# A change to a kernel

A Trainium2 kernel in Tile. Each change is traced through the code before it is run; then its result is given, and at the end why.

## The inputs

From the reference program:

~~~python
D_MODEL = 1024
BATCH = 1
SEQ = 256
DEPTH = 1
D_POOL = D_MODEL
POOL_GROUPS = 4
POOL_GROUP_DIM = D_POOL // POOL_GROUPS
POOL_WINDOWS = (2, 4, 8, 16)
D_MLSTM = D_MODEL
MLSTM_HEADS = 4
HEAD_DIM = D_MLSTM // MLSTM_HEADS
N_DIRS = 2
CONV_WIDTH = 5
CHUNK = 128
N_BRANCHES = 2
EPS = 1e-6
NEG_INIT = -1e30
SPLIT_SIZES = (D_POOL, D_POOL, D_MLSTM, D_MLSTM, D_MLSTM, D_MLSTM, D_MLSTM,
               2 * N_DIRS * MLSTM_HEADS, D_MODEL, D_MODEL)
D_IN = 2 * D_POOL + 5 * D_MLSTM + 2 * N_DIRS * MLSTM_HEADS + N_BRANCHES * D_MODEL
DEPTH_2 = 2
NORM_EPS = 1e-6
ROPE_THETA = 10000.0
Q_BLOCK = 128
A_HEADS = 8
A_HEAD_DIM = 64
IDX_HEADS = 8
IDX_DIM = 64
DSA_TOPK_MAX = 256
B_HEADS = 8
B_HEAD_DIM = 64
MOBA_BLOCK = 256
MOBA_TOPK = 3
MOBA_Q_CHUNK = 16
EVEN_IN_COLS = int(sum(EVEN_COLS))
EVEN_SPLITS = tuple(int(c) for c in np.cumsum(EVEN_COLS)[:-1])
EVEN_OUT_COLS = A_HEADS * A_HEAD_DIM + B_HEADS * B_HEAD_DIM
C_HEADS = 16
C_NOPE = 64
C_ROPE = 32
C_V = 64
def setup_inputs(seed=0):
    out = dict(first_inputs(seed))
    for name, value in second_inputs(seed + 1).items():
        if name != "x":
            out[name + "_2"] = value
    return out
def setup_inputs(seed=0):
    import zlib
    import numpy as np
    out = dict(_drawn_inputs(seed))
    spreads = {}
    factors = {'conv_qk_b': 6.537,
     'b_igate': 8.0,
     'attn_norm_2': 3.763,
     'ffn_norm_2': 8.0,
     'final_norm_2': 2.863,
     'mla_q_norm_2': 8.0,
     'mla_kv_norm_2': 8.0,
     'peer_w_q_2': 3.795,
     'peer_sub_keys_2': 3.802,
     'peer_u_2': 4.185,
     'peer_v_2': 3.783}
    for name, (base, spread) in spreads.items():
        noise = np.random.default_rng([zlib.crc32(name.encode()), seed]).standard_normal(out[name].shape)
        drawn = base * np.exp(spread * noise) if base else spread * noise
        out[name] = __import__('jax').numpy.asarray(drawn.astype(out[name].dtype))
    for name, factor in factors.items():
        out[name] = (out[name] * factor).astype(out[name].dtype)
    return out
~~~

## The kernel

This version passes the check below. Parts that the changes do not touch are left out, as marked.

~~~python
import math
from contextlib import ExitStack
import numpy as np
import concourse.bass as bass
import concourse.tile as tile
from concourse import mybir
import concourse._compat as _compat
def _quiet(msg, *args, **kwargs):
    pass
_compat.warn_once_per_call_stack = _quiet
_compat.log.warn_once_per_call_stack = _quiet
try:
# ... lines 13 to 21 left out
AF = mybir.ActivationFunctionType
OP = mybir.AluOpType
AX = mybir.AxisListType
PSUM = bass.MemoryType.PSUM
S = 256
D = 1024
KT = 8
EPS = 1e-6
NEG = -1e30
# ... lines 31 to 36 stand in the diff
    ("mlstm_g", 8), ("merge_b", 16), ("norm_post", 8), ("attn0", 8), ("attn1", 8),
    ("ffn0", 8), ("ffn1", 8), ("final", 8), ("q_norm", 6), ("kv_norm", 2), ("inv64", 1),
    ("inv32", 1), ("sgn64", 1), ("sgn32", 1), ("pick", 2),
]
VEC_AT = {}
_n = 0
for _name, _w in VEC_COLS:
    VEC_AT[_name] = (_n, _w)
    _n += _w
NVEC = _n
def _drain(gen):
    for _ in gen:
        pass
class Filler:
# ... lines 51 to 54 left out
    def add(self, gen):
        self.gens.append(gen)
    def run(self, budget, after=None):
        if after is not None:
            with self.tc.issue_after(after):
                self.run(budget)
            return
        self.credit += budget
        while self.gens and self.credit > 0:
            try:
                self.credit -= next(self.gens[0])
            except StopIteration:
                self.gens.pop(0)
        if not self.gens:
            self.credit = 0.0
    def drain(self):
        while self.gens:
            _drain(self.gens.pop(0))
        self.credit = 0.0
class Stream:
    def __init__(self, net, aps, on_pool, ahead=2, loads=4):
        self.net = net
        self.aps = aps
        self.on_pool = on_pool
# ... lines 79 to 83 left out
    def load(self):
        n = self.net
        ap = self.aps[len(self.raw)]
        t = n.wraw.tile([128, 1024], F32, name="wraw", bufs=self.loads)
        t = t[:, :ap.shape[1]]
        n.nc.sync.dma_start(t, ap)
        self.raw.append(t)
    def _split(self):
# ... lines 92 to 97 left out
        hi = n.wpart.tile([128, 1024], F32R, name="whi")[:, :w]
        lo = n.wpart.tile([128, 1024], F32R, name="wlo")[:, :w]
        n.nc.scalar.activation(hi, r, AF.Copy)
        eng = n.nc.gpsimd if j in self.on_pool else n.nc.vector
        i = eng.tensor_tensor(lo, r, hi.bitcast(F32), op=OP.subtract)
        if j not in self.on_pool:
            self.last = i.ins
        self.raw[j] = True
        self.parts.append((hi, lo))
# ... lines 107 to 120 left out
class Norm:
# ... lines 122 to 129 left out
        first = self.ss is None
# ... lines 131 to 134 left out
    def split(self, i, x):
        n = self.net
        hi, lo = (t[:, i, :] for t in self.parts)
        g = n.vec(self.gain, i)
        return (n.nc.scalar.activation(hi, x, AF.Copy, scale=g),
                n.nc.vector.scalar_tensor_tensor(lo, x, g, hi.bitcast(F32), op0=OP.mult, op1=OP.subtract))
    def square(self, i, x):
# ... lines 142 to 144 left out
        if e == len(self.acc) and i < self.k - self.direct:
            self.acc.append(n.const.tile([128, S], F32, name=f"nacc{e}", bufs=1))
# ... lines 147 to 162 left out
    def add(self, i, x):
        if self.parts:
            self.split(i, x)
        self.square(i, x)
    def rows(self, pool, mul=None):
# ... lines 168 to 178 left out
        nc.gpsimd.tensor_tensor(r, v, n.half, op=OP.pow)
# ... lines 180 to 182 left out
class Net:
    def __init__(self, ctx, tc, a):
# ... lines 185 to 187 left out
        pool = lambda name, bufs, **k: ctx.enter_context(tc.tile_pool(name=name, bufs=bufs, **k))
        self.const = pool("const", 1)
        self.wraw = pool("wraw", 4)
        self.wpart = pool("wpart", 3)
        self.psum = pool("psum", 1, space=PSUM)
        c = self.const
        self.half = c.tile([128, 2], F32, name="half")
        table = c.tile([128, 2], F32, name="table")
# ... lines 196 to 202 stand in the diff
        self.load_x(0)
        cg = c.tile([128, 256], F32, name="cg")
        nc.gpsimd.dma_start(cg, a["cg"])
        self.ident = cg[:, 0:128]
        self.iota = cg[:, 128:256]
        self.ones = c.tile([128, 128], F32, name="ones")
        nc.gpsimd.memset(self.ones, 1.0)
        nc.vector.tensor_copy(self.identb, self.ident)
        nc.gpsimd.memset(self.half, -0.5)
        self.iota2 = c.tile([128, 128, 2], F16, name="iota2")
        nc.vector.tensor_copy(self.iota2, self.iota[:, :, None].to_broadcast([128, 128, 2]))
        self.rope = {}
        self.t2 = 6
# ... lines 216 to 221 stand in the diff
    def vec(self, name, i=None):
        o, w = VEC_AT[name]
        if i is None:
            return self.vecs[:, o:o + w]
        return self.vecs[:, o + i:o + i + 1]
    def ps(self, tag, bufs=1):
        return self.psum.tile([128, 512], F32, name="ps_" + tag, tag=tag, bufs=bufs)
    def mm_ps(self):
        return self.ps("mm", 2)
# ... lines 231 to 236 left out
    def follow(self, i):
        if self.spun is not None:
            self.order([self.spun, i])
            self.spun = None
        self.last_mm = i
    def spin(self, n, bank="b3"):
        t = self.ps(bank)
        last = self.last_mm
# ... lines 245 to 249 left out
        self.spun = last
# ... lines 251 to 258 left out
    def split(self, hi, lo, src, scale=None):
        nc = self.nc
        if scale is None:
            nc.scalar.activation(hi, src, AF.Copy)
            nc.vector.tensor_tensor(lo, src, hi.bitcast(F32), op=OP.subtract)
        else:
            nc.scalar.activation(hi, src, AF.Copy, scale=scale)
            nc.vector.scalar_tensor_tensor(lo, src, scale, hi.bitcast(F32), op0=OP.mult, op1=OP.subtract)
    def lin(self, out, w, act, k=KT, by_k=None):
        wh, wl = w
        ah, al = act
        if by_k:
            for i in by_k:
                self.mm(out, wh[:, i, :], ah[:, i, :], i == by_k[0], False)
                self.mm(out, wh[:, i, :], al[:, i, :], False, False)
                self.mm(out, wl[:, i, :], ah[:, i, :], False, i == by_k[-1])
            return
        for i in range(k):
            self.mm(out, wh[:, i, :], ah[:, i, :], i == 0, False)
            self.mm(out, wh[:, i, :], al[:, i, :], False, False)
        for i in range(k):
            self.mm(out, wl[:, i, :], ah[:, i, :], False, i == k - 1)
    def unit(self, stream, k=KT):
        h, l = stream.next()
        r = lambda t: t.rearrange("p (k m) -> p k m", k=k)
        return r(h), r(l)
# ... lines 285 to 289 left out
    def tok(self, outs, w, act, k0, first, last, n=512):
# ... lines 291 to 293 left out
        for i in range(kk):
            for c, out in enumerate(outs):
# ... lines 296 to 299 left out
    def spread(self, pool, r):
        rb = self.aux()
        for c in range(2):
            self.mm(rb[:, c * 128:(c + 1) * 128], r[:, c:c + 1].to_broadcast([128, 128]), self.ident, c == 0, c == 1)
        return rb[:, :S]
    def renorm(self, pool, g, rb, parts, **kw):
        full = pool.tile([128, KT, S], F32, name="nt", **kw)
        for i in range(KT):
            t = full[:, i, :]
            self.nc.vector.scalar_tensor_tensor(t, self.x[:, i, :], self.vec(g, i), rb, op0=OP.mult, op1=OP.mult)
            self.split(parts[0][:, i, :], parts[1][:, i, :], t)
    def rope_tables(self, q, dim, after=None):
        nc = self.nc
        with self.tc.tile_pool(name="ropew", bufs=1) as p:
# ... lines 314 to 318 left out
            nc.vector.tensor_scalar(ang, posf, self.vec(f"inv{dim}", 0), None, op0=OP.mult)
            tabs = []
            for shift in (0.25, 0.0):
# ... lines 322 to 327 left out
                parts.append(2 * math.pi - sum(parts))
# ... lines 329 to 339 left out
                tabs.append(t)
            nc.vector.tensor_scalar(tabs[1], tabs[1], self.vec(f"sgn{dim}", 0), None, op0=OP.mult)
        return tabs
    def rope_scaled(self, q, tabs, rb, dim):
        self.rope[dim] = []
        for i, t in enumerate(tabs):
            o = q.tile([128, S], F32, name=f"ropes{dim}_{i}", bufs=2)
            self.nc.vector.tensor_tensor(o, t, rb, op=OP.mult)
# ... lines 348 to 353 stand in the diff
        selrow = c1[:64, 0:1024].rearrange("p (r m) -> p r m", r=8)
        cnt = c1[:, 1024:2048].rearrange("p (g t) -> p g t", g=4)
        maskb = p.tile([128, 2, 512], BF, name="maskb")
        selc = p.tile([128, 8, 64], F32R, name="selc")
        rows = [0, 1, 2, 3, 32, 33, 34, 35]
        nc.gpsimd.memset(selc.bitcast(F32), 0.0)
        for i, r in enumerate(rows):
            nc.gpsimd.memset(selc[:, i, r:r + 1].bitcast(F32), 1.0)
        hbm = p.tile([128, 16], F32, name="hbm")
        nc.vector.tensor_scalar(hbm, self.vec("merge_b"), 0.5, None, op0=OP.mult)
        h = self.xg
        st.prime()
        nrm = Norm(self, p, KT, D, "norm_pre", h, engines=("pool", "vector"))
        acts = [nrm.split(i, self.x[:, i, :])[0] for i in range(KT)]
# ... lines 368 to 374 stand in the diff
        wh, wl = self.unit(st)
        ps = self.ps("b2")
        for q in range(2):
            o = ps[:64, q * S:(q + 1) * S]
            s = slice(q * 64, q * 64 + 64)
            self.lin(o, (wh[:, :, s], wl[:, :, s]), h)
        LI, F, E, R, T, S2, X1, FL = (g[:, i, :] for i in range(8))
        LF, A, B, M, NM = F, E, R, T, S2
        for i, t in enumerate((LI, F)):
            nc.vector.tensor_tensor(t, ps[:64, i * S:(i + 1) * S], rb[:64], op=OP.mult)
            nc.vector.tensor_scalar(t, t, self.vec("gate_b", i)[:64], None, op0=OP.add)
        aT = p.tile([128, 2, 64], F32, name="aT")
        def gate_math():
            nc.scalar.activation(E, F, AF.Abs)
            nc.scalar.activation(E, E, AF.Exp, scale=-1.0)
            nc.vector.tensor_scalar(R, E, 2.0, None, op0=OP.add)
            nc.vector.reciprocal(R, R)
            yield 1
            nc.vector.tensor_tensor(T, E, R, op=OP.mult)
            nc.vector.tensor_tensor(S2, T, T, op=OP.mult)
            nc.vector.tensor_scalar(X1, S2, 1.0 / 15, None, op0=OP.mult)
            for c in (13, 11, 9):
                nc.vector.scalar_tensor_tensor(X1, X1, 1.0 / c, S2, op0=OP.add, op1=OP.mult)
            yield 1
            for c in (7, 5, 3):
                nc.vector.scalar_tensor_tensor(X1, X1, 1.0 / c, S2, op0=OP.add, op1=OP.mult)
            nc.vector.scalar_tensor_tensor(X1, X1, 1.0, T, op0=OP.add, op1=OP.mult)
            nc.vector.tensor_scalar(LF, F, 0.0, None, op0=OP.min)
            nc.vector.scalar_tensor_tensor(LF, X1, -2.0, LF, op0=OP.mult, op1=OP.add)
            yield 1
            fw, bw = slice(0, 32), slice(32, 64)
            nc.vector.tensor_tensor_scan(B[fw], ones[fw], LF[fw], 0.0, op0=OP.mult, op1=OP.add)
            nc.vector.tensor_tensor_scan(B[bw, ::-1], ones[bw], LF[bw, ::-1], 0.0, op0=OP.mult, op1=OP.add)
            nc.vector.tensor_tensor(A, LI, B, op=OP.subtract)
            nc.vector.tensor_tensor_scan(M[fw], ones[fw], A[fw], NEG, op0=OP.mult, op1=OP.max)
            nc.vector.tensor_tensor_scan(M[bw, ::-1], ones[bw], A[bw, ::-1], NEG, op0=OP.mult, op1=OP.max)
            yield 1
            nc.vector.scalar_tensor_tensor(X1, B, -1.0, M, op0=OP.mult, op1=OP.subtract)
            nc.scalar.activation(FL, X1, AF.Exp)
            nc.vector.tensor_scalar(NM, M, -1.0, None, op0=OP.mult)
            pt = self.aux()
            for c in range(2):
                self.tr(pt[:, c * 64:(c + 1) * 64], A[:, c * 128:(c + 1) * 128])
# ... lines 418 to 459 stand in the diff
            if u == 3:
# ... lines 461 to 470 stand in the diff
            def sa(i):
                hd, d = divmod(i, 2)
                if d == 0:
                    kq[hd] = self.ps("b0" if hd % 2 == 0 else "b1")
                    for sc in range(2):
                        o = kq[hd][:, sc * S:(sc + 1) * S]
                        s = slice(sc * 128, (sc + 1) * 128)
                        n = 0
# ... lines 479 to 485 left out
                for sc in range(2):
                    self.mm(E[:, sc * S:(sc + 1) * S], selrow[:, d * 4 + hd, :], NM, False, True)
                r = rows[d * 4 + hd]
                Dm[i] = p.tile([128, 2, S], F32, name="Dm", tag="t2", bufs=self.t2)
                for sc in range(2):
                    nc.scalar.activation(Dm[i][:, sc, :], E[:, sc * S:(sc + 1) * S], AF.Exp,
                                         bias=aT[:, sc, r:r + 1])
            def sb(i):
                hd, d = divmod(i, 2)
# ... lines 495 to 499 left out
                self.split(ph, pl, Pf)
                Pm[i] = (ph, pl)
            def sc_(i):
                hd, d = divmod(i, 2)
                ph, pl = Pm[i]
                o = self.ps("b2")
                for e in range(2):
                    s = slice(hd * 256 + e * 128, hd * 256 + (e + 1) * 128)
                    n = 0
                    for sc in range(2):
                        for vv, pp in ((vH, ph), (vH, pl), (vL, ph)):
                            self.mm(o[:, e * S:(e + 1) * S], vv[:, sc, s], pp[:, sc, :], n == 0, n == 5)
                            n += 1
                for sc in range(2):
                    for pp in (ph, pl):
                        self.mm(den[:64, :S], selc[:, d * 4 + hd, :], pp[:, sc, :],
                                i == 0 and sc == 0 and pp is ph, i == 7)
                nc.scalar.activation(num[d][:, hd].rearrange("p a b -> p (a b)"), o, AF.Copy)
# ... lines 518 to 522 left out
        hb = num[0].rearrange("p h e t -> p (h e) t")
        hrd = LI
        ob = b8("s10", F32)
        yb = (b8("s2", F32R), b8("s3", F32R))
        def finish():
# ... lines 528 to 530 left out
            ss = self.ps("b0")
            yield 1
            for hd in range(4):
                rb = self.aux()
                for d in range(2):
                    self.mm(rb[:, d * S:(d + 1) * S], selrow[:, d * 4 + hd, :], hrd, True, True)
                for d in range(2):
                    nc.vector.tensor_tensor(num[d][:, hd], num[d][:, hd],
                                            rb[:, None, d * S:(d + 1) * S].to_broadcast([128, 2, S]), op=OP.mult)
                hh = hb[:, 2 * hd:2 * hd + 2, :]
                nc.vector.tensor_tensor(hh, num[0][:, hd], num[1][:, hd], op=OP.add)
# ... lines 542 to 551 left out
            nc.gpsimd.tensor_tensor(r, v, self.half[:, 0:1].to_broadcast([128, 8]), op=OP.pow)
            yield 1
            for hd in range(4):
                rb = self.spread(p, r[:, 2 * hd:2 * hd + 2])
                for e in range(2):
                    m = 2 * hd + e
                    nc.vector.scalar_tensor_tensor(hb[:, m, :], hb[:, m, :], self.vec("mlstm_g", m), rb,
                                                   op0=OP.mult, op1=OP.mult)
                s = slice(2 * hd, 2 * hd + 2)
# ... lines 561 to 566 stand in the diff
            nc.scalar.activation(th, ps, AF.Tanh, scale=0.5)
            nc.vector.scalar_tensor_tensor(dst, th, 1.0, ps, op0=OP.add, op1=OP.mult)
        def cols(n, f):
            for m in range(n):
                w = self.unit(st)
# ... lines 572 to 578 stand in the diff
            nc.scalar.activation(th, ps, AF.Tanh, scale=0.5)
            nc.vector.scalar_tensor_tensor(ob[:, m, :], th, 1.0, ob[:, m, :], op0=OP.add, op1=OP.mult)
        cols(8, gate_o)
        fill.add(finish())
        upad = p.tile([128, 2, S + 16], F32, name="upad")
        nc.gpsimd.memset(upad[:, :, 0:8], 0.0)
        nc.gpsimd.memset(upad[:, :, S + 8:], 0.0)
        pooled = {}
        def pool_split(g):
            ph = p.tile([128, 2, S], F32R, name="plh", tag="ph", bufs=2)
            pl = p.tile([128, 2, S], F32R, name="pll", tag="pl", bufs=2)
            self.split(ph, pl, pooled[g])
            pooled[g] = (ph, pl)
        def pool_in(m, ps):
            g, j = divmod(m, 2)
# ... lines 594 to 597 left out
            src, lo, hi = upad, 0, S + 16
            for lv in range(g + 1):
                dst = p.tile([128, 2, S + 16], F32, name="win", bufs=2)
                a, b = (1, 0) if lv == 0 else (n // 2, n // 2)
                l2, h2 = lo + a, hi - b
                nc.gpsimd.tensor_tensor(dst[:, :, l2:h2], src[:, :, l2 - a:h2 - a], src[:, :, l2 + b:h2 + b],
                                        op=OP.add)
                src, lo, hi = dst, l2, h2
                n *= 2
            pf = p.tile([128, 2, S], F32, name="pf", bufs=3)
            nc.gpsimd.tensor_tensor(pf, src[:, :, 8:S + 8], cnt[:, g:g + 1, :].to_broadcast([128, 2, S]),
                                    op=OP.mult)
            nc.gpsimd.tensor_tensor(pf, pf, upad[:, :, 8:S + 8], op=OP.subtract)
            pooled[g] = pf
            if g >= 2:
                pool_split(g - 2)
        cols(8, pool_in)
        tg = [b8("s6", F32), b8("s7", F32)]
        for br in range(2):
# ... lines 617 to 623 stand in the diff
            for j, w in enumerate(self.units4(st)):
                m = u * 4 + j
                ps = self.ps(f"b{j}")[:, :S]
                self.lin(ps, w, pooled[m // 2], 2)
                t = p.tile([128, S], F32, name="cy", bufs=2)
                nc.vector.scalar_tensor_tensor(t, ps, self.vec("pool_scale", m), za[:, m, :],
                                               op0=OP.mult, op1=OP.mult)
                self.split(ya[0][:, m, :], ya[1][:, m, :], t, 0.5)
            if u == 0:
                pool_split(2)
                pool_split(3)
        for m in range(8):
            w = self.unit(st)
# ... lines 637 to 642 stand in the diff
            ps = self.mm_ps()[:, :S]
            self.lin(ps, w, ya)
            nc.vector.scalar_tensor_tensor(tg[0][:, m, :], tg[0][:, m, :], 1.0, ps, op0=OP.add, op1=OP.mult)
            nc.vector.tensor_tensor(tg[1][:, m, :], tg[1][:, m, :], tg[0][:, m, :], op=OP.add)
            self.split(mg[0][:, m, :], mg[1][:, m, :], tg[1][:, m, :], 0.5)
        o = b8("s10", F32)
        post = Norm(self, p, KT, D, engines=("pool", "vector"))
        for m in range(8):
            w = self.unit(st)
            ps = self.mm_ps()[:, :S]
            self.lin(ps, w, mg)
            nc.scalar.activation(o[:, m, :], ps, AF.Copy, scale=self.vec("norm_post", m))
            post.square(m, ps)
        self.spin(5)
        rb = self.spread(p, post.rows(p))
        self.spin(6)
        rbs = p.tile([128, S], F32, name="rbs2", tag="rbs")
        nc.scalar.activation(rbs, rb, AF.Copy)
        nxt = Norm(self, p, KT, D, "attn0", self.xg, b8("s2", F32), ("vector", "pool"), direct=0)
        ups, his, los = {}, [], []
        for m in range(8):
            pool = m in (2, 4, 7)
            eng = nc.gpsimd if pool else nc.vector
            ups[m] = [eng.tensor_tensor(o[:, m, :], o[:, m, :], rbs if pool else rb, op=OP.mult),
                      eng.tensor_tensor(self.x[:, m, :], self.x[:, m, :], o[:, m, :], op=OP.add)]
            hi, lo = nxt.split(m, self.x[:, m, :])
            his.append(hi)
            los.append(lo)
        self.order([i for m in (2, 4, 7) for i in ups[m]])
        self.order(ups[0] + ups[1] + los[:1] + ups[3] + los[1:3] + ups[5] + los[3:4] + ups[6] + los[4:])
        for m in range(8):
            his.append(nxt.square(m, self.x[:, m, :]))
        self.order(his)
        return nxt
    def enter(self, p, gain):
        nxt = Norm(self, p, KT, D, gain, self.xg)
# ... lines 679 to 704 left out
    def roped(self, st, p, h, k, dsts, dim, perm, fill=None):
        prev = None
        for dst in dsts:
            w = self.unit(st, k)
            ps = self.mm_ps()[:, :S]
            self.lin(ps, w, h, k)
# ... lines 711 to 714 left out
            if fill is not None:
                fill.run(1)
        self.rope_end(p, *prev, dim, perm)
    def attend(self, p, heads, score, parts, mask, vof, scale, dst, base, spin=0, diag=True):
# ... lines 719 to 723 left out
        def sa(i):
# ... lines 725 to 729 left out
            ps = [self.mm_ps() if i % 4 >= 2 else self.ps(f"b{q}") for q in range(2)]
# ... lines 731 to 733 left out
            for part in range(parts):
                for j in range(2):
                    for q in range(2):
                        seq.append(score(v[q][:, j, :nk], part, pair(hp + q)[j], c, nk, part == parts - 1))
            self.order(seq)
            for q in range(2):
# ... lines 740 to 742 left out
                nc.vector.tensor_scalar(mx, mx, -scale, None, op0=OP.mult)
                e = Pt[i + q] = p.tile([128, 2, S], F32, name="aP", bufs=4)
                for j in range(2):
                    hd = pair(hp + q)[j]
                    nc.scalar.activation(e[:, j, :nk], t[:, j, :], AF.Exp, bias=mx[:, j:j + 1], scale=scale,
# ... lines 748 to 762 left out
        def sc(i):
# ... lines 764 to 783 left out
        def sd(i):
# ... lines 785 to 793 left out
            self.split(dst[0][:, k0:k0 + 4, s], dst[1][:, k0:k0 + 4, s],
                       ps.rearrange("p (m q) -> p m q", m=4))
        n = len(tasks)
        for step in range(n + 5):
            for f, lag in ((sd, 5), (sc, 3), (sb, 2), (sa, 0)):
# ... lines 799 to 802 left out
    def out_proj(self, st, act, nxt, by_k):
        for m in range(8):
            w = self.unit(st)
            ps = (self.mm_ps() if m % 4 < 2 else self.ps(f"b{m % 4 - 2}"))[:, :S]
            self.lin(ps, w, act, by_k=by_k)
# ... lines 808 to 810 left out
    def even(self, st, p, nrm):
        nc = self.nc
        b8 = lambda tag, dt: p.tile([128, KT, S], dt, name=tag, tag=tag)
        self.t2 = 4
        perm, causal, tri = self.att_consts(p)
        h = self.xg
        r = nrm.rows(p)
        self.rope_scaled(p, self.rope_tables(p, 64), self.spread(p, r), 64)
        fill = Filler()
# ... lines 820 to 822 left out
        ps = self.ps("b2")[:, :S]
        self.lin(ps, self.unit(st), h)
# ... lines 825 to 828 left out
        ps = self.aux()
        for c in range(2):
            self.tr(ps[:, c * 128:c * 128 + 72], vw[:72, c * 128:(c + 1) * 128])
        for c in range(2):
            o = ps[:, c * 128:c * 128 + 72]
            nc.scalar.activation(va[:, c, :], o[:, :64], AF.Copy, scale=r[:, c:c + 1])
            nc.scalar.activation(iw[:, c, :], o[:, 64:72], AF.Copy, scale=r[:, c:c + 1])
        self.roped(st, p, h, KT, [ik] + iq, 64, perm)
# ... lines 837 to 840 left out
        def index():
            for c in range(2):
                nk = 128 * (c + 1)
                acc = work[c][:, :nk]
                for qd in range(2):
                    ps = [self.ps(f"b{q}").rearrange("p (j n) -> p j n", j=2)[:, :, :nk] for q in range(2)]
                    seq = []
                    for j in range(2):
                        for q in range(2):
                            b = slice(q * 64, q * 64 + 64)
                            seq.append(self.mm(ps[q][:, j], iq[qd * 2 + j][b, c * 128:(c + 1) * 128], ik[b, :nk],
                                               True, True))
                    self.order(seq)
                    for q in range(2):
                        rl = p.tile([128, 2, S], F32, name="rl", bufs=2)
                        nc.scalar.activation(rl[:, :, :nk], ps[q], AF.Relu)
                        for j in range(2):
                            hd = qd * 4 + q + 2 * j
                            if hd == 0:
                                nc.vector.tensor_scalar(acc, rl[:, 0, :nk], iw[:, c, 0:1], None, op0=OP.mult)
                            else:
                                nc.vector.scalar_tensor_tensor(acc, rl[:, j, :nk], iw[:, c, hd:hd + 1], acc,
                                                               op0=OP.mult, op1=OP.add)
                        yield 1
                nc.vector.tensor_scalar(acc, acc, w_scale, None, op0=OP.mult)
                dg = work[c][:, c * 128:nk]
                nc.vector.tensor_tensor(dg, dg, tri, op=OP.add)
                for r in range(8):
                    m8 = p.tile([128, 8], F32, name="m8", bufs=2)
                    nc.vector.max(m8, acc)
                    nc.vector.match_replace(acc, m8, acc, GONE)
                    if r % 2 == 1:
                        yield 1
                nc.vector.tensor_scalar(acc, acc, GONE / 2, NEG, op0=OP.is_gt, op1=OP.mult)
                nc.vector.tensor_tensor(dg, dg, tri, op=OP.add)
                nc.vector.tensor_copy(sel[:, c, :nk], acc)
                yield 1
        fill.add(index())
        self.roped(st, p, h, KT, [ka] + qa + kb + qb, 64, perm, fill)
        vb = p.tile([128, 2, 512], F32, name="vb")
        outs = [self.mm_ps(), self.mm_ps()]
        for u in range(4):
            hh, ll = st.next()
            t3 = lambda t: t.rearrange("p (k m) -> p k m", k=2)
            self.tok(outs, (t3(hh), t3(ll)), h, 2 * u, u == 0, u == 3)
            fill.run(1)
        for c in range(2):
            nc.scalar.activation(vb[:, c, :], outs[c], AF.Copy, scale=r[:, c:c + 1])
        fill.drain()
        p.tile([128, 8], F32, name="gap2")
        o = (b8("s2", F32R), b8("s3", F32R))
# ... lines 892 to 899 left out
        return self.out_proj(st, o, Norm(self, p, KT, D, "ffn0", self.xg), [4, 5, 6, 7, 0, 1, 2, 3])
    def mla(self, st, p, nrm):
        nc = self.nc
        b8 = lambda tag, dt: p.tile([128, KT, S], dt, name=tag, tag=tag)
        self.t2 = 4
        perm, causal, tri = self.att_consts(p)
        pick = self.vec("pick")
        h = self.xg
# ... lines 908 to 911 left out
        kvg, qg = (tuple(p.tile([128, k, S], F32R, name=f"{n}{q}") for q in range(2)) for n, k in (("kvg", 2), ("qg", 6)))
        kvn = Norm(self, p, 2, 256, "kv_norm", kvg)
        qn = Norm(self, p, 6, 768, "q_norm", qg)
        for m in range(2):
            w = self.unit(st)
            ps = self.ps(f"b{m}")[:, :S]
            self.lin(ps, w, h)
            kvn.split(m, ps)
# ... lines 920 to 922 left out
        self.rope_scaled(p, tabs, self.spread(p, r), 32)
        self.roped(st, p, h, KT, [kr], 32, perm)
# ... lines 925 to 927 left out
        for m in range(6):
            w = self.unit(st)
            ps = (self.mm_ps() if m % 4 < 2 else self.ps(f"b{m % 4}"))[:, :S]
            self.lin(ps, w, h)
            qn.add(m, ps)
        rq = qn.rows(p, r)
        kn = b8("s2", F32)
        v = p.tile([128, 2, D], F32, name="v", tag="s3")
        kb = p.tile([128, S], F32, name="kb")
        nc.vector.tensor_copy(kb, self.spread(p, rk))
        for u in range(2):
            for j, w in enumerate(self.units4(st)):
                ps = self.ps(f"b{j}")[:, :S]
                self.lin(ps, w, kvg, 2)
                nc.vector.tensor_tensor(kn[:, u * 4 + j, :], ps, kb, op=OP.mult)
        for u in range(2):
            hh, ll = st.next()
            t3 = lambda t: t.rearrange("p (k m) -> p k m", k=2)
            outs = [self.mm_ps(), self.mm_ps()]
            self.tok(outs, (t3(hh), t3(ll)), kvg, 0, True, True)
            for c in range(2):
                nc.scalar.activation(v[:, c, u * 512:(u + 1) * 512], outs[c], AF.Copy, scale=rk[:, c:c + 1])
        qb = p.tile([128, S], F32, name="qb")
        nc.vector.tensor_copy(qb, self.spread(p, rq))
# ... lines 952 to 954 left out
        qp = b8("s4", F32)
        for m in range(8):
            w = self.unit(st, 6)
            ps = self.mm_ps()[:, :S]
            self.lin(ps, w, qg, 6)
            nc.vector.tensor_tensor(qp[:, m, :], ps, qb, op=OP.mult)
        o = (b8("s0", F32R), b8("s1", F32R))
# ... lines 962 to 968 left out
        return self.out_proj(st, o, Norm(self, p, KT, D, "ffn1", self.xg), range(KT))
    def peer(self, st, layer, p, ctx, nrm):
        nc = self.nc
        tc = self.tc
        fill = Filler(tc)
        self.t2 = 3
        h = self.xg
# ... lines 976 to 979 left out
        def a_unit(i2):
            w = self.unit(st)
            ps = self.mm_ps()[:, :S]
            self.lin(ps, w, h)
            nc.scalar.activation(A[i2 // 64][:, i2 % 64, :], ps, AF.Gelu)
        with tc.tile_pool(name="pk", bufs=1) as k:
# ... lines 986 to 988 left out
            rb = k.tile([128, S], F32, name="rbs")
            nc.vector.tensor_copy(rb, self.spread(k, r))
# ... lines 991 to 993 left out
            def scores(g, q):
# ... lines 995 to 997 left out
                scs[g] = k.tile([128, 2, 128], F32, name="sc", bufs=12)
                for c in range(2):
                    nc.scalar.activation(scs[g][:, c, :], ps[:, c * 128:(c + 1) * 128], AF.Copy, scale=r[:, c:c + 1])
            def tops(g):
                hd, half = divmod(g, 2)
                for c in range(2):
                    s = scs[g][:, c, :]
                    t = k.tile([128, 128], F32, name="sc2", bufs=2)
                    v, ix = v16[:, c, hd, half], i16[:, c, hd, half]
# ... lines 1007 to 1084 left out
            for g in range(16):
                w = self.unit(st)
                ps = self.mm_ps()[:, :S]
                self.lin(ps, w, h, by_k=range(KT) if g == 15 else None)
                q = k.tile([128, S], F32, name="qT", bufs=3)
                nc.scalar.activation(q, ps, AF.Copy)
                if prev is not None:
                    scores(*prev)
                    fill.add(tops(prev[0]))
                prev = (g, q)
                fill.run(1.4, st.last)
            scores(*prev)
            fill.add(tops(prev[0]))
            fill.add(route(0))
            fill.add(route(1))
            self.renorm(k, f"ffn{layer}", rb, h)
            for i2 in range(64):
                a_unit(i2)
                fill.run(1.2, st.last)
            fill.drain()
        b = ctx.enter_context(tc.tile_pool(name="pg", bufs=1))
        A[1] = b.tile([128, 64, S], F32, name="A1")
        def gates(half):
            n = slice(half * 64, half * 64 + 64)
            def rows(t, ts, w):
                return t[:, ts].rearrange("p (j r) -> p j r", r=2)[:, :, None, :].to_broadcast([128, 4, w, 2])
            for t0 in range(0, S, 8):
# ... lines 1112 to 1128 left out
                av = A[half][:, :, ts]
                nc.vector.tensor_tensor(av, ps.rearrange("p (t i) -> p i t", t=8), av, op=OP.mult)
                yield 0.6
        fill.add(gates(0))
        for i2 in range(64, 128):
            a_unit(i2)
            fill.run(1.4)
        fill.drain()
        fill.add(gates(1))
        acc = [self.ps(f"b{i}") for i in range(4)]
        wt = {}
        def w_split(i2):
            if i2 >= 128:
                return
            if i2 % 4 == 0:
                wt["t"] = self.xg[1 - i2 // 4 % 2]
            t = wt["t"]
            j = i2 % 4
            hi, lo = t[:, 2 * j, :], t[:, 2 * j + 1, :]
            self.split(hi, lo, A[i2 // 64][:, i2 % 64, :], 1.0 / GS)
            wt[i2] = (hi, lo)
        w_split(0)
        for i2 in range(128):
            if i2 == 63:
                fill.drain()
            vh, vl = self.unit(st)
            w_split(i2 + 1)
            hi, lo = wt.pop(i2)
            passes = ((vh, hi), (vh, lo), (vl, hi))
# ... lines 1158 to 1164 left out
            fill.run(1.4)
        if layer == 0:
            nxt = Norm(self, b, KT, D, "attn1", self.xg, A[0], ("vector", "pool"), direct=0)
        else:
            nxt = Norm(self, b, KT, D, room=A[0], engines=("vector", "pool"))
        ups, his, los = [], [], []
        for m in range(8):
            xm = self.x[:, m, :]
            ups.append(nc.vector.tensor_tensor(xm, acc[m // 2][:, (m % 2) * S:(m % 2 + 1) * S], xm, op=OP.add))
            if layer == 0:
                hi, lo = nxt.split(m, xm)
                his.append(hi)
                los.append(lo)
# ... lines 1178 to 1183 left out
    def final(self, p, out, nrm):
        nc = self.nc
        rb = self.spread(p, nrm.rows(p))
        o = p.tile([128, KT, S], F32, name="o")
        ov = out.rearrange("p (k t) -> p k t", k=KT)
        for m in range(8):
            nc.scalar.activation(o[:, m, :], self.x[:, m, :], AF.Copy, scale=self.vec("final", m))
        for m in (0, 3, 6):
            s = slice(m, min(m + 3, 8))
            nc.vector.tensor_tensor(o[:, s, :], o[:, s, :], rb[:, None, :].to_broadcast([128, s.stop - m, S]),
                                    op=OP.mult)
            nc.sync.dma_start(ov[:, s, :], o[:, s, :])
def _stream_aps(a, parts):
    rows = lambda name: [a[name][i] for i in range(a[name].shape[0])]
# ... lines 1198 to 1204 stand in the diff
    for layer in range(2):
        if layer == 1 and "mla" in parts:
            aps += rows("w3a") + rows("w3b") + rows("w3c")
        if f"peer{layer}" in parts:
            on_pool.update(range(len(aps) + 1, len(aps) + 48, 2))
            aps += [a["wq"][layer * 16 + i] for i in range(16)] + rows(f"u{layer}") + rows(f"v{layer}")
    return aps, on_pool
ALL = ("first", "even", "peer0", "mla", "peer1", "final")
def network(tc, a, out, parts=ALL):
    with ExitStack() as ctx:
        net = Net(ctx, tc, a)
        st = Stream(net, *_stream_aps(a, parts))
# ... lines 1217 to 1242 left out
        else:
            tc.nc.sync.dma_start(out.rearrange("p (k t) -> p k t", k=KT), net.x)
def _units(w):
    k, n = w.shape
    kt, mt = k // 128, n // 128
    return np.ascontiguousarray(w.reshape(kt, 128, mt, 128).transpose(2, 1, 0, 3)).reshape(mt, 128, kt * 128)
def _tok_units(w):
    k, n = w.shape
    u = w.reshape(k // 256, 2, 128, n // 512, 512).transpose(3, 0, 2, 1, 4)
    return np.ascontiguousarray(u).reshape(-1, 128, 1024)
def _quads(u):
    m, p, n = u.shape
    return np.ascontiguousarray(u.reshape(m // 4, 4, p, n).transpose(0, 2, 1, 3)).reshape(m // 4, p, 4 * n)
def _col(v):
    return np.asarray(v).reshape(-1, 128).T
def layout(inp):
# ... lines 1259 to 1261 left out
    ua, za, q, k, v, o, zb = (cut(i) for i in range(7))
    gt = w_in[:, 7168:7184]
    ga, gb = w_in[:, 7184:8208], w_in[:, 8208:9232]
    gates = np.zeros((1024, 128), np.float32)
    gb_col = np.zeros((128, 2), np.float32)
    for d in range(2):
        for which in range(2):
            at = which * 64 + d * 32
            gates[:, at:at + 4] = gt[:, d * 8 + which * 4:d * 8 + which * 4 + 4]
        gb_col[d * 32:d * 32 + 4, 0] = f("b_igate")[0, d]
# ... lines 1272 to 1279 stand in the diff
    hw = f("hyb_w_in_2")[0]
    at = np.cumsum([0, 512, 64, 64, 512, 64, 8, 512, 512, 512])
    qa, ka, va, iq, ik, iw, qb, kb, vb = (hw[:, at[i]:at[i + 1]] for i in range(9))
    vw = np.zeros((1024, 128), np.float32)
    vw[:, :64] = va
    vw[:, 64:72] = iw
    a["w2"] = np.concatenate([_units(vw), _units(np.concatenate([ik, ik], 1)), _units(iq),
                              _units(np.concatenate([ka, ka], 1)), _units(qa), _units(kb), _units(qb), _tok_units(vb),
                              _units(f("hyb_w_out_2")[0])])
    mw = f("mla_w_in_2")[0]
    kr = mw[:, 1024:1056]
    uq = f("mla_w_uq_2")[0].reshape(768, 16, 96)
    uqr = uq[:, :, 64:].reshape(768, 4, 2, 2, 32).transpose(0, 1, 3, 2, 4).reshape(768, 512)
    ukv = f("mla_w_ukv_2")[0].reshape(256, 16, 128)
    a["w3a"] = np.concatenate([_units(mw[:, 768:1024]), _units(np.concatenate([kr] * 4, 1)), _units(mw[:, :768]),
                               _quads(_units(ukv[:, :, :64].reshape(256, 1024))),
                               _tok_units(ukv[:, :, 64:].reshape(256, 1024))])
    a["w3b"] = np.concatenate([_units(uqr), _units(uq[:, :, :64].reshape(768, 1024))])
    a["w3c"] = _units(f("mla_w_out_2")[0])
    a["wq"] = np.concatenate([_units(f("peer_w_q_2")[i]) for i in range(2)])
    sk = f("peer_sub_keys_2").reshape(2, 16, 128, 128)
    a["sk"] = np.ascontiguousarray(sk.transpose(0, 3, 1, 2)).reshape(2, 128, 2048)
    for i in range(2):
        u = f("peer_u_2")[i].reshape(128, 128, 8, 128)
        a[f"u{i}"] = np.ascontiguousarray(u.transpose(1, 3, 2, 0)).reshape(128, 128, 1024)
        a[f"v{i}"] = np.ascontiguousarray(f("peer_v_2")[i].reshape(128, 128, 1024).transpose(1, 0, 2))
    cw = f("conv_qk_w")[0].reshape(5, 16, 128).transpose(2, 1, 0).reshape(128, 80)
    rot = lambda d: np.tile((1.0 / (10000.0 ** (np.arange(0, d, 2, dtype=np.float32) / np.float32(d)))).astype(np.float32),
                            256 // d).reshape(128, 1)
    sgn = lambda d: np.tile(np.repeat(np.array([-1.0, 1.0], np.float32), d // 2), 128 // d).reshape(128, 1)
    vec = {"norm_pre": _col(f("norm_pre_g")[0]), "conv_w": cw, "conv_b": _col(f("conv_qk_b")[0]), "gate_b": gb_col,
# ... lines 1311 to 1317 left out
    a["vecs"] = np.concatenate([vec[n] for n, _ in VEC_COLS], 1)
    a["xT"] = f("x")[0].T.reshape(8, 128, 256).transpose(1, 0, 2).reshape(128, 2048)
    a["pos"] = f("positions_2").astype(np.int32).reshape(1, 256)
    ident = np.eye(128, dtype=np.float32)
    iota = np.tile(np.arange(128, dtype=np.float32), (128, 1))
    a["cg"] = np.concatenate([ident, iota], 1)
# ... lines 1324 to 1326 left out
    a["ca"] = np.concatenate([perm(32), perm(16), tri, tri], 1)
# ... lines 1328 to 1333 left out
    cnt = np.tile(cnt.reshape(1, 1024), (128, 1))
    src = np.arange(256).reshape(2, 128).T[:, :, None]
    dst = np.arange(256)[None, None, :]
    mf = np.where(src <= dst, 0.0, NEG).astype(np.float32).reshape(128, 512)
    mb = np.where(src >= dst, 0.0, NEG).astype(np.float32).reshape(128, 512)
    a["c1"] = np.concatenate([sel.reshape(128, 1024), cnt], 1)
    a["mk"] = np.concatenate([mf, mb], 1)
    return {k: np.ascontiguousarray(v) for k, v in a.items()}
def kernel(**inputs):
# ... lines 1343 to 1352 left out
    y = np.asarray(r.results[0]["out_y"]).reshape(128, 8, 256)
    return np.ascontiguousarray(y.transpose(2, 1, 0)).reshape(1, 256, 1024)
~~~

## The check

Each version is built for the chip and then run in the instruction-level simulator with its race detector on. The run must end, and the outputs must be finite and agree with the reference within bounds. A version can fail by a data race, a semaphore race, a deadlock, NaN or inf, wrong values, a read of memory that it has not written, or a refusal by the build. The simulator fills memory that was never written with NaN and refuses most reads of bytes that still belong to an earlier tile. Tile gives a tile its slot at its first write; tiles of one tag take their slots in the order in which the code first writes them, while other ready work may be reordered; a deadlock over slots is found when the kernel is built.

## Change 1, to the kernel above

~~~diff
--- before.py
+++ after.py
@@ -31,6 +31,7 @@
 GONE = -3e38
 RND = 12582912.0
 GS = 32768.0
+VALUES_AFTER = [2, 5, 8, 11]
 CAND = [16, 8, 5, 4, 3, 2, 2, 2]
 VEC_COLS = [
     ("norm_pre", 8), ("conv_w", 80), ("conv_b", 16), ("gate_b", 2), ("pool_scale", 8),
@@ -196,7 +197,7 @@
         self.identb = c.tile([128, 128], BF, name="identb")
         c.tile([128, 16], F32, name="gap0")
         self.x = c.tile([128, KT, S], F32, name="x")
-        self.xg = tuple(c.tile([128, KT, S], F32R, name=n) for n in ("xh", "xl"))
+        self.take_xg()
         self.vecs = c.tile([128, NVEC], F32, name="vecs")
         c.tile([128, 48], F32, name="gap1")
         nc.sync.dma_start(self.vecs, a["vecs"])
@@ -216,6 +217,8 @@
         self.spun = None
         self.last_mm = None
         nc.scalar.activation(table, self.half, AF.Copy)
+    def take_xg(self):
+        self.xg = tuple(self.const.tile([128, KT, S], F32R, name=n, tag=n) for n in ("xh", "xl"))
     def load_x(self, i):
         xv = self.a["xT"].rearrange("p (k t) -> p k t", k=KT)
         self.nc.sync.dma_start(self.x[:, i:i + 4, :], xv[:, i:i + 4, :])
@@ -348,6 +351,7 @@
             self.rope[dim].append(o)
     def first(self, st, p):
         nc = self.nc
+        p.tile([128, 24], F32, name="gap4")
         b8 = lambda tag, dt: p.tile([128, KT, S], dt, name=tag, tag=tag)
         c1 = p.tile([128, 2048], F32, name="c1")
         maskf = p.tile([128, 2, 512], F32, name="maskf", tag="s10")
@@ -368,7 +372,10 @@
         self.order(acts + [nrm.square(i, self.x[:, i, :]) for i in range(KT)])
         r = nrm.rows(p)
         rb = p.tile([128, S], F32, name="rbs", tag="rbs")
-        nc.vector.tensor_copy(rb, self.spread(p, r))
+        rp = self.spread(p, r)
+        spread = self.last_mm
+        nc.vector.tensor_copy(rb, rp)
+        hn = (b8("s8", F32R), b8("s9", F32R))
         g = p.tile([64, 8, S], F32, name="gates")
         ones = p.tile([64, S], F32, name="ones_r")
         nc.gpsimd.memset(ones, 1.0)
@@ -418,42 +425,34 @@
             nc.vector.tensor_copy(aT, pt[:, :128].rearrange("p (c r) -> p c r", c=2))
             yield 1
         fill = Filler()
-        pads = []
-        for i in range(3):
-            t = p.tile([128, S + 4], F32, name=f"pad{i}")
-            nc.gpsimd.memset(t[:, 0:2], 0.0)
-            nc.gpsimd.memset(t[:, S + 2:], 0.0)
-            pads.append(t)
         qH, qL, kH, kL = (b8(f"s{i}", F32R) for i in (2, 3, 4, 5))
-        def conv(m, ps):
-            t = pads[m % 3]
-            nc.vector.tensor_tensor(t[:, 2:S + 2], ps, rb, op=OP.mult)
+        def normalise():
+            for q in range(4):
+                t = self.ps(f"b{2 + q % 2}")
+                for i in (2 * q, 2 * q + 1):
+                    o = t[:, i % 2 * S:(i % 2 + 1) * S]
+                    nc.vector.scalar_tensor_tensor(o, self.x[:, i, :], self.vec("norm_pre", i), rp,
+                                                   op0=OP.mult, op1=OP.mult)
+                    self.split(hn[0][:, i, :], hn[1][:, i, :], o)
+        def conv(m, t):
+            ps, z = t[:, :S], t[:, S:]
             y = p.tile([128, S], F32, name="cy", bufs=2)
             wcol = lambda j: self.vec("conv_w", m * 5 + j)
-            nc.scalar.activation(y, t[:, 0:S], AF.Identity, scale=wcol(0), bias=self.vec("conv_b", m))
-            for j in range(1, 5):
-                nc.vector.scalar_tensor_tensor(y, t[:, j:j + S], wcol(j), y, op0=OP.mult, op1=OP.add)
-            th = p.tile([128, S], F32, name="cth", bufs=2)
-            nc.scalar.activation(th, y, AF.Tanh, scale=0.5)
-            nc.vector.scalar_tensor_tensor(y, th, 1.0, y, op0=OP.add, op1=OP.mult)
+            nc.scalar.activation(y, ps, AF.Identity, scale=wcol(2), bias=self.vec("conv_b", m))
+            for j in (0, 1, 3, 4):
+                lo, hi = max(0, 2 - j), S - max(0, j - 2)
+                nc.vector.scalar_tensor_tensor(y[:, lo:hi], ps[:, lo + j - 2:hi + j - 2], wcol(j), y[:, lo:hi],
+                                               op0=OP.mult, op1=OP.add)
+            nc.scalar.activation(z, y, AF.Tanh, scale=0.5)
+            nc.vector.scalar_tensor_tensor(z, z, 1.0, y, op0=OP.add, op1=OP.mult)
             hi, lo, sc = (qH, qL, 0.5 / 16) if m < 8 else (kH, kL, 0.5)
-            self.split(hi[:, m % 8, :], lo[:, m % 8, :], y, sc)
+            self.split(hi[:, m % 8, :], lo[:, m % 8, :], z, sc)
         vH = p.tile([128, 2, D], F32R, name="vH", tag="s6")
         vL = p.tile([128, 2, D], F32R, name="vL", tag="s7")
-        outs = None
-        for m in range(16):
-            w = self.unit(st)
-            ps = self.mm_ps()[:, :S]
-            self.lin(ps, w, h)
-            conv(m, ps)
-            if m == 2:
-                nc.sync.dma_start(c1, self.a["c1"])
-                nc.sync.dma_start(maskf, self.a["mk"].rearrange("p (d n) -> p d n", d=2))
-            if m % 2 == 0:
-                continue
-            half, u = divmod(m // 2, 4)
+        def values(u):
+            half, u = divmod(u, 4)
             if u == 0:
-                outs = [self.ps(f"b{2 * half + c}") for c in range(2)]
+                outs[:] = [self.ps(f"b{2 * half + c}") for c in range(2)]
             hh, ll = st.next()
             t3 = lambda t: t.rearrange("p (k m) -> p k m", k=2)
             self.tok(outs, (t3(hh), t3(ll)), h, 2 * u, u == 0, u == 3)
@@ -461,10 +460,26 @@
                 for c in range(2):
                     s = slice(half * 512, (half + 1) * 512)
                     self.split(vH[:, c, s], vL[:, c, s], outs[c], r[:, c:c + 1])
+        outs = []
+        for u in range(4):
+            if u == 2:
+                self.spun = spread
+            values(u)
+        normalise()
+        banks = [self.mm_ps, self.mm_ps, lambda: self.ps("b0"), lambda: self.ps("b1")]
+        for m in range(16):
+            w = self.unit(st)
+            t = banks[m % 4]()
+            self.lin(t[:, :S], w, hn)
+            conv(m, t)
+            if m == 2:
+                nc.sync.dma_start(c1, self.a["c1"])
+                nc.sync.dma_start(maskf, self.a["mk"].rearrange("p (d n) -> p d n", d=2))
+            if m in VALUES_AFTER:
+                values(4 + VALUES_AFTER.index(m))
+        h = hn
         nc.vector.tensor_copy(maskb, maskf)
-        _drain(gate_math())
-        self.renorm(p, "norm_pre", rb, h, tag="s10")
-        num = [p.tile([128, 4, 2, S], F32, name=f"num{d}", tag=f"s{8 + d}") for d in range(2)]
+        num = [self.const.tile([128, 4, 2, S], F32, name="num", tag=n) for n in ("xh", "xl")]
         den = self.ps("b3")
         def mlstm():
             kq, Dm, Pm = {}, {}, {}
@@ -561,6 +576,7 @@
                 nc.vector.tensor_tensor(hb[:, s, :], hb[:, s, :], ob[:, s, :], op=OP.mult)
                 self.split(yb[0][:, s, :], yb[1][:, s, :], hb[:, s, :], 0.25)
                 yield 1
+        fill.add(gate_math())
         fill.add(mlstm())
         def sil(dst, ps):
             th = p.tile([128, S], F32, name="cth", bufs=2)
@@ -572,7 +588,7 @@
                 ps = self.mm_ps()[:, :S]
                 self.lin(ps, w, h)
                 f(m, ps)
-                fill.run(1)
+                fill.run(1.3)
         cols(8, lambda m, ps: sil(ob[:, m, :], ps))
         def gate_o(m, ps):
             th = p.tile([128, S], F32, name="cth", bufs=2)
@@ -617,7 +633,7 @@
             cols(8, lambda m, ps, br=br: nc.scalar.activation(
                 tg[br][:, m, :], ps, AF.Tanh, scale=0.5, bias=hbm[:, br * 8 + m:br * 8 + m + 1]))
         fill.drain()
-        za = b8("s9", F32)
+        za = self.const.tile([128, KT, S], F32, name="za", tag="xl")
         cols(8, lambda m, ps: sil(za[:, m, :], ps))
         ya = (b8("s4", F32R), b8("s5", F32R))
         for u in range(2):
@@ -637,6 +653,7 @@
             ps = self.mm_ps()[:, :S]
             self.lin(ps, w, yb)
             nc.vector.scalar_tensor_tensor(tg[1][:, m, :], tg[1][:, m, :], 1.0, ps, op0=OP.add, op1=OP.mult)
+        self.take_xg()
         mg = self.xg
         for m in range(8):
             w = self.unit(st)
@@ -1198,7 +1215,7 @@
     aps = []
     on_pool = set()
     if "first" in parts:
-        on_pool.update(i for i in range(4, 25) if i % 3)
+        on_pool.update(range(5, 24))
         aps += rows("w1")
     if "even" in parts:
         aps += rows("w2")
@@ -1272,8 +1289,9 @@
         gb_col[d * 32:d * 32 + 4, 1] = f("b_fgate")[0, d]
     mix = np.concatenate([_units(f("pool_mix_w")[0, g]) for g in range(4)])
     a = {}
-    qk = np.concatenate([_units(q), _units(k)]).reshape(8, 2, 128, 1024)
-    qkv = np.concatenate([qk, _tok_units(v)[:, None]], 1).reshape(24, 128, 1024)
+    qk, vu = np.concatenate([_units(q), _units(k)]), _tok_units(v)
+    at = [0] + [m + 1 for m in VALUES_AFTER] + [16]
+    qkv = np.concatenate([vu[:4]] + [t for i in range(5) for t in (qk[at[i]:at[i + 1]], vu[4 + i:5 + i])])
     a["w1"] = np.concatenate([_units(gates), qkv, _units(zb), _units(o),
                               _units(ua), _units(ga), _units(gb), _units(za), _quads(mix),
                               _units(f("w_proj_mlstm")[0]), _units(f("w_proj_pool")[0]), _units(f("w_out")[0])])
~~~

### Trace

1. The diff in order.
 - `VALUES_AFTER = [2, 5, 8, 11]`: a new constant.
 - `take_xg`: `xh`/`xl` become explicit tags of the `const` pool, with one slot each.
 - `gap4`: 96 bytes per partition in `p`.
 - `rp`, `spread`, `hn`: the spread PSUM tile stays live, and `hn` takes tags `s8`/`s9`.
 - The pads go. `normalise()` uses PSUM `b2`/`b3`, `conv` works in PSUM, and `values(u)` is split out.
 - A new loop order runs with `banks`; `h = hn`; `num` moves to `const` tags `xh`/`xl`.
 - `gate_math` moves into the filler, and the budget goes from 1 to 1.3.
 - `za` moves to tag `xl`, and `take_xg()` runs again before `mg`.
 - `on_pool` becomes `range(5, 24)`; the host layout of `w1` is reordered.

2. Weight order. The kernel consumes gates, then `values(0..3)`, then m=0,1,2, value 4, m=3,4,5, value 5, m=6,7,8, value 6, m=9,10,11, value 7, m=12..15. The host has `at` = [0,3,6,9,12,16] and emits `vu[:4]`, qk 0-2, vu 4, qk 3-5, vu 5, qk 6-8, vu 6, qk 9-11, vu 7, qk 12-15, then `vu[8:9]`, an empty slice of shape (0,128,1024). The total is 4+16+4 = 24 units, as before. `_tok_units` puts the half outermost, so index 4 is half 1, u 0, and `divmod(4, 4)` gives (1, 0). The orders match.

3. Which `h` does `values` see? It is a closure over `h`, which is rebound by `h = hn`. The last call is at m=11, inside the loop; the rebinding stands after the loop. All eight calls therefore read the unnormalised `xg` and scale by `r[:, c:c + 1]`, as before. The later `cols` read `hn`, which holds x·gain·r, what `renorm` used to write into `xg`. `outs[:] =` mutates the list made before the first call, so no local name is left unbound.

4. `normalise`: `scalar_tensor_tensor(o, self.x[:, i, :], vec, rp)`. The two tensor inputs are SBUF and PSUM. The Trainium skill's PSUM page allows VectorE one PSUM tensor input and 4-byte writes; `o` is fp32. Pair q=0 goes to `b2`, q=1 to `b3`, q=2 to `b2`, q=3 to `b3`; each pair fills columns 0-255 and 256-511 before the next tile of its tag. Vector and Scalar both touch that bank, and Tile serialises accesses by two engines to one bank of a tensor. All eight `hn` slices are written before m=0 reads them.

5. Does `rp` survive until then? `aux` is left out. Between `rp` and the end of `normalise`, the printed code takes only `b2` (gates), `b0`/`b1` (values 0-3) and `b2`/`b3`. The next `aux` call is `pt` in `gate_math`, after `normalise`. Even if `aux` shared the `mm` tag, the first `mm_ps` comes at m=0, also later. `rp` is not displaced.

6. `conv` by hand. The old form was y[s] = Σ w_j·x[s+j-2] with zero padding. New: j=2 covers the whole row with the bias; j=0 gives lo=2, hi=256, reading ps[0:254]; j=1 reads ps[0:255] into y[1:256]; j=3 reads ps[1:256] into y[0:255]; j=4 reads ps[2:256] into y[0:254]. The edges match the padding. No factor `rb` is needed, because `hn` is already normalised. `z = t[:, S:]` is written by ScalarE before it is read; `(z, z, 1.0, y)` has one PSUM input. `split(..., z, sc)` reads PSUM and SBUF. All are legal.

7. PSUM slots. `b0`/`b1` hold values 0-3, closed by the split at `u == 3`, before m=2 takes `b0` and m=3 `b1`. `b2`/`b3` are taken by `values(4)` after m=2 and released by the split after m=11; conv uses only mm, `b0` and `b1`. `den` takes `b3` and the kernel's `kq` takes `b0`/`b1` after the loop. Does a stale written bit from the vector writes in `b2` matter? `tok` starts with `u == 0` as first, and engine writes do not change the bits; nothing accumulates onto normalised data.

8. `self.spun = spread` at u=2. `follow` then orders the spread matmul before the first matmul of `values(2)`. The spread depends on the norm, not on any value, so the edge points forward in program order and closes no cycle. The same kind of object is stored by `spin` (`self.spun = last`).

9. The `xh`/`xl` chain. `xg` is last read by `values(7)`. Then `num[0]`/`num[1]` are first written in `mlstm`. `num[1]` is last read in `finish`, which `fill.drain()` ends before `za` is written. `za` is last read in the mix loop; `hb`, a view of `num[0]`, ends in `finish`. The second `take_xg()` follows both, and `mg` writes it before reading. All tiles are 8 KiB per partition. Does any printed line between use the stale `self.xg`? None does; `nxt` takes it afterwards. Every earlier accessor stands earlier in program order, so these slots give no cycle.

10. `hn` in `s8`/`s9` lives until the `za` columns. The former holders, `num` and `za`, have left those tags. `s10`: `maskf` is copied to `maskb` before `ob` is written; `nt` is gone. Space falls, since three pads of 1040 bytes go and 96 bytes come.

11. The filler is the place where delay could deadlock. `mlstm` takes tags `ph`/`pl` (2 slots), as does `pool_split`, whose tiles live until the mix; it also reads `vH`/`vL`, whose slots `tg` takes. If `mlstm` fell behind its old progress, a later tile would wait on a longer-lived one. `gate_math` costs 5 yields of 1. After k runs the old credit for `mlstm` is k, the new one 1.3k − 5. At k=16: 20.8, so 21 yields and 16 for `mlstm`, against 16. The earliest `pool_split` is at m=4 or 5 of the third `cols`, k=20 or 21: 26 or 28 yields, leaving 21 or 23 against 20 or 21. At the first `tg` write k=24: 32 yields, leaving 27 against 24. The yields of `mlstm` are in left-out lines, but its progress there is never behind the version that passed. Is running ahead harmful? `finish` is added only after `gate_o`, so `ob` is complete, and its `yb` slots follow `mlstm`'s reads of `qH`/`qL`.

12. `gate_math` writes `aT`, `NM` and `FL`; the queue is first in, first out (`self.gens[0]`), so all of it is traced before `mlstm` starts. The gate inputs LI and F are computed earlier.

13. `on_pool` 5..23: GpSimd takes `r` and `hi` from `wraw`/`wpart`, both SBUF, so no PSUM operand reaches it. `self.last` is used only in `peer`, after units off the pool have set it. This costs speed at most.

14. Weighing. No step leads to a fault. The riskiest new access is the reuse of `xh`/`xl` by `num`, `za` and the new `xg`, with the filler's pace beside it. The first is closed by `fill.drain()` before `za` and by `self.take_xg()` standing after the mix loop; the second by 1.3k − 5 reaching k before `pool_split`. The remaining doubt is in left-out lines (`aux`, `mm`, the yields of `mlstm`). The forecast is that the version passes.

Verdict before the run: it passes the check (chance of passing: 88 in 100).

### Result

The version passed the check. It also gave the right result on a Trainium2 chip.

## Why change 1 passed

A near version deadlocked:

~~~text
DeadlockException: Deadlock detected!
Tile Ph_2247 (needed by I-2249, InstActivation from kernel.py::265) is waiting for a slot of tag 'ph' of pool 'first' (bufs=2); all of that tag's slots are held by plh_2137, plh_2241.
Tile s6_2251 (needed by I-2284, InstActivation from kernel.py::633) is waiting for a slot of tag 's6' (without tag= or offset=, a tile's tag is its name) of pool 'first' (bufs=1); all of that tag's slots are held by vH_247.
Tile ps_mm_2345 (needed by I-2346, InstMatmult from kernel.py::237) is waiting for a slot of tag 'mm' of pool 'psum' (bufs=2); all of that tag's slots are held by ps_mm_2259, ps_mm_2309.
[cut]
~~~

From that version to this one:

~~~diff
--- before.py
+++ after.py
@@ -589,5 +589,5 @@
                 self.lin(ps, w, h)
                 f(m, ps)
-                fill.run(1.15)
+                fill.run(1.3)
         cols(8, lambda m, ps: sil(ob[:, m, :], ps))
         def gate_o(m, ps):
~~~

The easiest place to break was the pace of the filler. `gate_math` now stands before `mlstm` in the one queue and yields 1 five times, so after k runs `mlstm` gets about 1.3k − 5 yields, where it used to get k (unit costs assumed; `mlstm`'s own yields are left out).

`pool_split` takes the two `ph` slots with tiles that live until the mix. At m=7, k=23, the second is taken. With `fill.run(1.3)` there have been 30 yields, 24 for `mlstm` (all it has), against 23 before.

The near version's 1.15 gives 27 yields, 22 for `mlstm`, one short. That fits the message: `Ph_2247` waits for `ph`, held by `plh_2137` and `plh_2241`. The likely cycle is as follows. The `plh` tiles are freed by the mix, which stands behind the `tg` columns. `s6_2251`, likely `tg[0]`, waits for `vH_247`, which `mlstm` still has to read after its `Ph`. The `mm` banks then fill behind it.

The deciding rule comes from the message: a tile waits until a slot of its tag is free. The order of first writes does the rest. In the earlier passing kernel `_drain(gate_math())` ran outside the filler, so 1 per column was enough.

The trace in hindsight. Step 11 decided it: it named the `ph`/`pl` slots and the `vH`/`vL` slots that `tg` takes, and its counts recompute (k=16: 21 yields, 16 for `mlstm`; k=24: 32, 27 of them behind `gate_math`). The near version's message names `ph`, and `s6`, the tag of `vH` and `tg[0]`; its third line, on `mm`, is one that step 11 did not name.



Step 11 assumed unit yields in `mlstm` and the tag of its tile, both in left-out lines; the message confirms the `ph` tag. Steps 5, 7 and 8 leaned on left-out lines: `aux`, parts of `tok`, and the calls of `follow`. The pass settles that their use here holds in the simulator, and the chip run gave the right result.

To carry over. When work is put in front of a generator in a paced filler, recount how far the generator has got at each later first write of a tag it shares. Raise the budget until it is no further behind there than in the passing order.
